# A change to a kernel

A Trainium2 kernel in Tile for eight cores. Each change is traced through the code before it is run; then its result is given, and at the end why.

## The inputs

From the reference program:

~~~python
D_MODEL = 1024
BATCH = 1
SEQ = 512
DEPTH = 2
HEAD_DIM = 64
ROPE_THETA = 10000.0
EPS = 1e-6
NEG = -1e30
D_FF = 4 * D_MODEL
N_MEM = 256
MEM_HEADS = 4
NSA_HEADS = 12
NSA_KV_HEADS = 3
NSA_GQA = NSA_HEADS // NSA_KV_HEADS
CMP_BLOCK = 32
CMP_STRIDE = 16
CMP_HIDDEN = 256
SEL_BLOCK = 64
SEL_TOPK = 16
WINDOW = 512
NSA_Q_BLOCK = 32
SEL_FORCE = 1e9
DIL_PATTERNS = ((128, 1), (512, 4), (2048, 16))
N_DIL_GROUPS = 3
DIL_SLOTS = 8
DIL_Q_BLOCK = 64
N_A_LAYERS = DEPTH // 2
N_B_LAYERS = DEPTH - N_A_LAYERS
MEM_W = MEM_HEADS * HEAD_DIM
A_Q = NSA_HEADS * HEAD_DIM
A_KV = NSA_KV_HEADS * HEAD_DIM
A_GATES = 3 * NSA_HEADS
A_IN = A_Q + 6 * A_KV + MEM_W + A_GATES
A_OUT = A_Q + MEM_W
A_SPLITS = (A_Q, A_Q + A_KV, A_Q + 2 * A_KV, A_Q + 3 * A_KV, A_Q + 4 * A_KV, A_Q + 5 * A_KV, A_Q + 6 * A_KV, A_Q + 6 * A_KV + MEM_W)
B_Q = N_DIL_GROUPS * DIL_SLOTS * HEAD_DIM
B_IN = B_Q + MEM_W
B_OUT = DIL_SLOTS * HEAD_DIM + MEM_W
SHARED_KV = 2 * DIL_SLOTS * HEAD_DIM
~~~

The reference program's inputs, by name, type and shape, before any split over the cores:

~~~text
x: bfloat16 [1, 512, 1024]
mem: bfloat16 [1, 256, 1024]
attn_norm: bfloat16 [2, 1024]
mlp_norm: bfloat16 [2, 1024]
w_up: bfloat16 [2, 1024, 4096]
w_down: bfloat16 [2, 4096, 1024]
mem_norm: bfloat16 [2, 1024]
w_mem_kv: bfloat16 [2, 1024, 512]
mem_q_norm: bfloat16 [2, 64]
mem_k_norm: bfloat16 [2, 64]
a_w_in: bfloat16 [1, 1024, 2212]
a_w_out: bfloat16 [1, 1024, 1024]
a_q_norm: bfloat16 [1, 64]
a_k_norm: bfloat16 [1, 3, 64]
a_cmp_pos: bfloat16 [1, 2, 32, 64]
a_cmp_w1: bfloat16 [1, 2, 2048, 256]
a_cmp_b1: bfloat16 [1, 2, 256]
a_cmp_w2: bfloat16 [1, 2, 256, 64]
a_cmp_b2: bfloat16 [1, 2, 64]
kv_norm: bfloat16 [1024]
w_kv_shared: bfloat16 [1024, 1024]
kv_k_norm: bfloat16 [64]
b_w_in: bfloat16 [1, 1024, 1792]
b_w_out: bfloat16 [1, 768, 1024]
b_q_norm: bfloat16 [1, 3, 64]
~~~

## The kernel

This version passes the check below. Parts that the changes do not touch are left out, as marked.

~~~python
import numpy as np
import concourse.bass as bass
from concourse import mybir
BF = mybir.dt.bfloat16
F32 = mybir.dt.float32
FR = mybir.dt.float32r
I32 = mybir.dt.int32
OP = mybir.AluOpType
AF = mybir.ActivationFunctionType
AX = mybir.AxisListType.X
AXES = ("core_a", "core_b", "hbm")
GROUPS = [list(range(8))]
NEG = -1e30
NEG2 = -(2.0 ** 100)
EPS = 1e-6
# ... lines 16 to 21 left out
def _tables():
# ... lines 23 to 37 left out
    kp16 = (8 * np.arange(16)[None, :] + rho[:, None]).reshape(-1)
    keyposA = (128 * np.arange(4)[:, None] + kp16[None, :]).reshape(-1)
    n = np.arange(32)
    cend = 16 * n + 31
    for c in range(8):
        t = np.concatenate([8 * j + rho[c], 8 * j + rho[c]])
        rope[c] = cs(t)
        maskt[c] = np.where(keyposA[None, :] <= t[:64, None], 0, NEG2).reshape(64, 4, 128)
        ok = (cend[None, :] <= t[:, None]) & (n < 31)[None, :]
        cmq[c] = np.where(ok, 0, NEG)
        for g in range(3):
            cmk[c, 32 * g:32 * g + 32, g] = np.where(ok[:64].T, 0, NEG)
        flag[c, :, 0] = t >= 31
        ropec[c] = cs(cend[(12 * c + np.arange(12)) % 32])
    s2, jj = np.divmod(np.arange(128), 64)
    bandq = np.zeros((128, 4, 512), np.float32)
    bandk = np.zeros((128, 4, 512), np.float32)
    tq = keypos
    for i in range(4):
        ti = 8 * jj + i + 4 * s2
        d = ti[:, None] - keypos[None, :]
        bandq[:, i] = np.where((d >= 0) & (d <= 128), 0, NEG)
        d = tq[None, :] - ti[:, None]
        bandk[:, i] = np.where((d >= 0) & (d <= 128), 0, NEG)
    t0 = 8 * jj + 4 * s2
    d = t0[:, None] - t0[None, :]
    m1 = np.where(d >= 0, 0, NEG)
    m2 = np.where((d >= 0) & (d % 16 == 0), 0, NEG)
    m12q = np.concatenate([m1, m2], 1)
    m12k = np.concatenate([m1.T, m2.T], 1)
    return dict(rope=rope, maskt=maskt, cmq=cmq, cmk=cmk, flag=flag, ropec=ropec,
                bandq=bandq, bandk=bandk, m12q=m12q, m12k=m12k)
def kernel(tc, ins, outs):
    nc = tc.nc
    from contextlib import ExitStack
    with ExitStack() as es:
        cst = es.enter_context(tc.sbuf_pool(name="cst", bufs=1))
        wk = es.enter_context(tc.sbuf_pool(name="wk", bufs=2))
        pp = es.enter_context(tc.psum_pool(name="pp", bufs=8))
        _body(tc, nc, ins, outs, cst, wk, pp)
def _body(tc, nc, ins, outs, cst, wk, pp):
    V, S, G, T, SP = nc.vector, nc.scalar, nc.gpsimd, nc.tensor, nc.sync
    dbg = globals().get("_dbg", lambda *a: None)
    out = outs[0]
    np_bf = mybir.dt.np(BF)
    tb = _tables()
    f32_tabs = ("rope", "flag", "ropec", "maskt")
    dram = {k: nc.inline_tensor(v.astype(np.float32 if k in f32_tabs else np_bf), name="tab_" + k) for k, v in tb.items()}
    ident_d = nc.inline_tensor(np.eye(128, dtype=np.float32).astype(np_bf), name="tab_ident")
    sel_d = nc.inline_tensor(np.tile(np.eye(12, dtype=np.float32), (8, 1)), name="tab_sel")
    oneh = np.zeros((128, 256), np.float32)
    oneh[0, :128] = 1
    oneh[1, 128:] = 1
    oneh_d = nc.inline_tensor(oneh.astype(np_bf), name="tab_oneh")
# ... lines 92 to 98 left out
    def ps(name="b", dt=F32, n=512):
        return pp.tile([128, n], dt, name=name, tag="b")
# ... lines 101 to 103 left out
    def bcl(ap, n):
        return ap.unsqueeze(2).to_broadcast([ap.shape[0], ap.shape[1], n])
    def bcast(dst, src, repeat=None, rearrange=None, sizes=None):
        with tc.collective(replica_groups=GROUPS, shared_outs=[dst], sems=1) as cc:
            (r,) = cc.sems
            inc = cc.remote_dma_broadcast_einops(dst, src, remote_sem=r, repeat=repeat, rearrange=rearrange, sizes=sizes)
            cc.wait_inc(r, inc, acquire=[dst])
# ... lines 111 to 118 left out
    def load(gate, out, in_, depth=3):
# ... lines 120 to 124 left out
        chain.append(d)
# ... lines 126 to 130 left out
    idb = cst.tile([128, 128], BF, name="idb")
    S.dma_start(out=idb[:], in_=ident_d[:, :])
# ... lines 133 to 135 left out
    S.dma_start(out=grow[0:16, :], in_=ins["attn_norm"][:, :].rearrange("l (k p) -> (l k) p", p=128))
    S.dma_start(out=grow[16:32, :], in_=ins["mlp_norm"][:, :].rearrange("l (k p) -> (l k) p", p=128))
    S.dma_start(out=grow[32:40, :], in_=ins["kv_norm"][:].rearrange("(k p) -> k p", p=128))
    S.dma_start(out=grow[40:56, :], in_=ins["mem_norm"][:, :].rearrange("l (k p) -> (l k) p", p=128))
# ... lines 140 to 150 left out
    for i, (nm, g) in enumerate(gains):
# ... lines 152 to 156 left out
    w1r = cst.tile([64, 2, 2, 2, 256], FR, name="w1r", tag="w1r")
# ... lines 158 to 164 left out
    wq = cst.tile([128, 8, 1060], BF, name="wq", tag="W2")
    for h in range(2):
        SP.dma_start(out=wq[:, 4 * h:4 * h + 4, 0:768], in_=awin[:, 4 * h:4 * h + 4, 0:768])
        SP.dma_start(out=wq[:, 4 * h:4 * h + 4, 768:1060], in_=awin[:, 4 * h:4 * h + 4, 1920:2212])
    memx = cst.tile([32, 1024], BF, name="memx", tag="xb")
    SP.dma_start(out=memx[:], in_=ins["mem"][0])
    sel96 = cst.tile([96, 12], FR, name="sel96")
    SP.dma_start(out=sel96[:].bitcast(F32), in_=sel_d[:, :])
    b1 = cst.tile([4, 128], BF, name="b1")
    SP.dma_start(out=b1[:], in_=ins["a_cmp_b1"][0].rearrange("i (h p) -> (i h) p", p=128))
# ... lines 175 to 183 left out
    KT = cst.tile([128, 24, 128], FR, name="KT", tag="KT")
    flag = cst.tile([128, 1], F32, name="flag")
    SP.dma_start(out=flag[:], in_=dyn(dram["flag"]))
    oneh = cst.tile([128, 256], BF, name="oneh")
    SP.dma_start(out=oneh[:], in_=oneh_d[:, :])
# ... lines 189 to 197 left out
    wmem = [cst.tile([128, 8, 512], BF, name=f"wmem{l}", tag=f"M{l}") for l in range(2)]
    def load_wmem(gate):
        for l in range(2):
            for h in range(2):
                load(gate, wmem[l][:, 4 * h:4 * h + 4], ins["w_mem_kv"][l].rearrange("(k p) n -> p k n", p=128)[:, 4 * h:4 * h + 4])
# ... lines 203 to 207 left out
    def load_mlp(l, gate):
        wup.append(cst.tile([128, 8, 512], BF, name=f"wup{l}", tag="M0"))
        wdn.append(cst.tile([128, 4, 1024], BF, name=f"wdn{l}", tag="M1"))
# ... lines 211 to 216 left out
    idr = cst.tile([128, 128], FR, name="idr")
    V.tensor_copy(idr[:], idb[:])
    onesb = cst.tile([128, 128], BF, name="onesb")
    V.memset(onesb[:], 1.0)
    hall = cst.tile([128, 3072], FR, name="hall", tag="PT")
    kc4 = hall[0:64, 0:768].rearrange("p (i a n) -> p i a n", i=2, a=4)
    hidp = hall[0:96, 768:1280]
    hidg = hall[0:96, 1280:1792]
    G.memset(hall[0:64, 0:768].bitcast(F32), 0.0)
    gps = ps("gps", BF)
    T.transpose(gps[:, 0:56], grow[:], idb[0:56, 0:56])
    gT = cst.tile([128, 56], F32, name="gT")
    V.tensor_copy(gT[:], gps[:, 0:56])
    def gcol(i):
        return gT[:, 8 * i:8 * i + 8]
# ... lines 232 to 236 left out
    def mk_tab(a, b, i, rp, p0, p1):
        G.tensor_tensor(out=a[p0:p1], in0=rp[p0:p1, 0:64], in1=gall[p0:p1, i, :], op=OP.mult)
        G.tensor_tensor(out=b[p0:p1, 0:32], in0=rp[p0:p1, 64:96], in1=gall[p0:p1, i, 32:64], op=OP.mult)
        G.tensor_tensor(out=b[p0:p1, 32:64], in0=rp[p0:p1, 96:128], in1=gall[p0:p1, i, 0:32], op=OP.mult)
# ... lines 241 to 251 left out
    for nm in ("mq0", "mq1"):
        t = cst.tile([128, 64], F32, name="g_" + nm)
        G.tensor_copy(t[:], gall[:, GV[nm], :])
        mqg.append(t)
    def rsqrt(v, p, n):
        t = wk.tile([128, n], I32, name=f"rq_t{n}")
        y = wk.tile([128, n], F32, name=f"rq_y{n}")
        a = wk.tile([128, n], F32, name=f"rq_a{n}")
        V.tensor_scalar(out=t[0:p], in0=v.bitcast(I32), scalar1=1, scalar2=None, op0=OP.logical_shift_right)
        V.tensor_scalar(out=y[0:p].bitcast(I32), in0=t[0:p], scalar1=-1, scalar2=0x5F3759DF, op0=OP.mult, op1=OP.add)
        for _ in range(2):
            V.scalar_tensor_tensor(out=a[0:p], in0=y[0:p], scalar=-0.5, in1=y[0:p], op0=OP.mult, op1=OP.mult)
            V.tensor_tensor(out=a[0:p], in0=a[0:p], in1=v, op=OP.mult)
            V.scalar_tensor_tensor(out=y[0:p], in0=a[0:p], scalar=1.5, in1=y[0:p], op0=OP.add, op1=OP.mult)
        return y
    def norm_rope(U, p, H, epsw, parts, groups=None):
        sq = wk.tile([128, 512], F32, name="n_sq", bufs=1)
        sqv = sq[0:p, 0:H * 64].rearrange("p (h d) -> p h d", d=64)
        S.activation(sqv, U, AF.Square)
        ss = wk.tile([128, 8], F32, name="n_ss")
        V.tensor_reduce(out=ss[0:p, 0:H], in_=sqv, axis=AX, op=OP.add)
        v = wk.tile([128, 8], F32, name="n_v")
        V.tensor_scalar(out=v[0:p, 0:H], in0=ss[0:p, 0:H], scalar1=1.0 / 64, scalar2=epsw, op0=OP.mult, op1=OP.add)
        ri = rsqrt(v[0:p, 0:H], p, H)
        t1 = wk.tile([128, 512], F32, name="n_t1")
        t1v = t1[0:p, 0:H * 64].rearrange("p (h d) -> p h d", d=64)
        t2 = wk.tile([128, 512], F32, name="n_t2", bufs=1)
        t2v = t2[0:p, 0:H * 64].rearrange("p (h d) -> p h d", d=64)
        for h0, h1, ta, tbb, out in parts:
            n = h1 - h0
            V.tensor_tensor(out=t1v[:, h0:h1], in0=U[:, h0:h1], in1=bc(ta, n), op=OP.mult)
            if tbb is not None:
                V.tensor_tensor(out=t2v[:, h0:h1, 0:32], in0=U[:, h0:h1, 32:64], in1=bc(tbb[:, 0:32], n), op=OP.mult)
                V.tensor_tensor(out=t2v[:, h0:h1, 32:64], in0=U[:, h0:h1, 0:32], in1=bc(tbb[:, 32:64], n), op=OP.mult)
                V.tensor_tensor(out=t1v[:, h0:h1], in0=t1v[:, h0:h1], in1=t2v[:, h0:h1], op=OP.add)
        for h0, h1, ta, tbb, out in parts:
            for a, b in (groups or [(h0, h1)]):
                if a >= h0 and b <= h1:
                    V.tensor_tensor(out=out[:, a - h0:b - h0], in0=t1v[:, a:b], in1=bcl(ri[0:p, a:b], 64), op=OP.mult)
    def hilo_k(hi, lo, src, gi, ks):
        for k in ks:
            g = gT[:, 8 * gi + k:8 * gi + k + 1]
            S.activation(hi[:, k, :], src[:, k, :], AF.Copy, scale=g)
            V.scalar_tensor_tensor(out=lo[:, k, :], in0=src[:, k, :], scalar=g, in1=hi[:, k, :], op0=OP.mult, op1=OP.subtract)
    def hilo(src, gi, nm, p=128, n=64, ks=range(8)):
        hi = wk.tile([128, 8, n], BF, name=f"hi_{nm}", bufs=1)
        lo = wk.tile([128, 8, n], BF, name=f"lo_{nm}", bufs=1)
        hilo_k(hi, lo, src, gi, ks)
        return hi, lo
    xps = ps("xps", BF, 1024)
    for k in range(8):
        T.transpose(xps[:, 64 * k:64 * k + 64], x2[0:64, 128 * k:128 * k + 128], idb[0:64, 0:64])
    xpv = xps[:, 0:512].rearrange("p (k n) -> p k n", k=8)
    hi, lo = hilo(xpv, 0, "a")
    xT = cst.tile([128, 8, 64], F32, name="xT0", tag="xa")
    S.copy(xT[:], xpv)
    junk = wk.tile([128, 1024], BF, name="junk", tag="yb")
    ssx = cst.tile([128, 1], F32, name="ssx")
    S.activation(junk[:], x2[:], AF.Square, accum_out=ssx[:])
    wx = cst.tile([128, 1], F32, name="wx")
    V.tensor_scalar(out=wx[:], in0=ssx[:], scalar1=1.0 / 1024, scalar2=EPS, op0=OP.mult, op1=OP.add)
    epsw = cst.tile([128, 1], F32, name="epsw")
    V.tensor_scalar(out=epsw[:], in0=wx[:], scalar1=EPS, scalar2=None, op0=OP.mult)
    rx = rsqrt(wx[:], 128, 1)
    rxa = cst.tile([128, 1], F32, name="rxa")
# ... lines 317 to 322 stand in the diff
        for t, hl in enumerate((hi, lo)):
            st, sp = (k == 0 and t == 0), (k == 7 and t == 1)
            for b in range(2):
                T.matmul(pk[64 * b:64 * b + 64, 0:384], lhsT=hl[:, k, :], rhs=wkv[:, k, 384 + 384 * b:768 + 384 * b], start=st, stop=sp)
            for b in range(2):
                T.matmul(pc[64 * b:64 * b + 64, 0:192], lhsT=hl[:, k, :], rhs=wkv[:, k, 192 * b:192 * b + 192], start=st, stop=sp)
    w2r = cst.tile([128, 2, 2, 64], FR, name="w2r")
    G.tensor_copy(w2r[:], w2[:])
    cps = ps("cps", BF)
    T.transpose(cps[0:64, 0:8], pos[:], idb[0:8, 0:8])
    posT = cst.tile([64, 8], F32, name="posT")
    V.tensor_copy(posT[:], cps[0:64, 0:8])
    kvc = cst.tile([128, 3, 64], FR, name="kvc")
    S.activation(kvc[:], pc[:, 0:192].rearrange("p (g d) -> p g d", d=64), AF.Copy, scale=rxa[:])
    cps2 = ps("cps2")
    for g in range(3):
        T.matmul(cps2[0:64, 128 * g:128 * g + 128], lhsT=kvc[:, g, :], rhs=idr[:], start=True, stop=True)
    kcv = cps2[0:64, 0:384].rearrange("p (g i j) -> p g i j", g=3, i=2)
    kc4v = kc4.rearrange("p i a (g n) -> p i a g n", g=3)
    for i in range(2):
        for ha in range(4):
            o, x_, sc = kc4v[:, i, ha, :, 0:31], kcv[:, :, i, ha:ha + 61:2], posT[:, 4 * i + ha:4 * i + ha + 1]
            if ha < 2:
                V.tensor_scalar(out=o, in0=x_, scalar1=sc, scalar2=None, op0=OP.add)
            else:
                S.activation(o, x_, AF.Identity, bias=sc)
    hp_ = ps("hps")
    for i in range(2):
        for ha in range(4):
            T.matmul(hp_[0:96, 256 * i:256 * i + 256], lhsT=kc4[:, i, ha, :], rhs=w1r[:, i, ha // 2, ha % 2, :], start=(ha == 0), stop=(ha == 3))
    S.copy(hidp[:, 0:256], hp_[0:96, 0:256])
    V.tensor_copy(hidp[:, 256:512], hp_[0:96, 256:512])
    bcast(hidg, hidp, rearrange="R (S c) f -> S (R c) f", sizes={"c": 12})
    vb = cst.tile([128, 3, 66], FR, name="vb")
    V.memset(vb[:].bitcast(F32), 1.0)
    S.activation(vb[:, :, 0:64], pk[:, 192:384].rearrange("p (g d) -> p g d", d=64), AF.Copy, scale=rxa[:])
# ... lines 359 to 364 stand in the diff
    kTs = cst.tile([64, 384], FR, name="kTs")
    S.copy(kTs[:], kps[0:64, 0:384])
# ... lines 367 to 408 stand in the diff
              groups=[(0, 2), (2, 6), (6, 8)])
# ... lines 410 to 426 stand in the diff
    V.tensor_scalar(out=gate[:, :, 0], in0=gate[:, :, 0], scalar1=flag[:], scalar2=None, op0=OP.mult)
    dbg("gate", gate[:], [128, 6, 3])
    def mem_scores(l, qTm):
        mx = wk.tile([128, 2], F32, name="mmx")
        for hp in range(2):
            s_ = ps("ms")
            for hh in range(2):
                T.matmul(s_[:, 256 * hh:256 * hh + 256], lhsT=qTm[:, hp, :], rhs=KMv[:, 2 * hp + hh, l].rearrange("p k n -> p (k n)"), start=True, stop=True)
            for hh in range(2):
                V.tensor_reduce(out=mx[64 * hh:64 * hh + 64, hp:hp + 1], in_=s_[64 * hh:64 * hh + 64, 256 * hh:256 * hh + 256], axis=AX, op=OP.max)
        ng = wk.tile([128, 2], BF, name="mng")
        V.tensor_scalar(out=ng[:], in0=mx[:], scalar1=-1.0, scalar2=None, op0=OP.mult)
        return ng
    def mem_exp(l, qTm, ng):
        nps = ps("mnp", BF)
        for hp in range(2):
            T.transpose(nps[0:1, 128 * hp:128 * hp + 128], ng[:, hp:hp + 1], idb[:])
        V.tensor_copy(mnT[0:1, :], nps[0:1, 0:256])
        st = ps("mst")
        pT = wk.tile([128, 2, 4, 64], FR, name="mpT", bufs=1)
        for mk in range(2):
            T.matmul(st[:, 256 * mk:256 * mk + 256], lhsT=oneh[:, 0:128], rhs=mnT[:], start=True, stop=False, skip_group_check=True)
            for h in range(4):
                T.matmul(st[:, 256 * mk + 64 * h:256 * mk + 64 * h + 64], lhsT=KMv[:, h, l, mk, :],
                         rhs=qTm[:, h // 2, 64 * (h % 2):64 * (h % 2) + 64], start=False, stop=(h == 3), skip_group_check=True)
        S.activation(pT[:], st[:].rearrange("p (k h j) -> p k h j", k=2, h=4), AF.Exp, scale=0.125)
        return pT
    def mem_pv(l, pT, odst):
# ... lines 455 to 461 left out
        for hh in range(2):
            sl = slice(64 * hh, 64 * hh + 64)
            V.reciprocal(rd[sl], omv[sl, :, hh, 64])
            V.tensor_tensor(out=odst[sl], in0=omv[sl, :, hh, 0:64], in1=bcl(rd[sl], 64), op=OP.mult)
    o_a = cst.tile([128, 8, 64], F32, name="o_a", tag="x2")
    KTv = KT[:].rearrange("p (g b k) n -> p g b k n", g=3, b=2)
    Vgv = Vg[:].rearrange("p (b k) (g d) -> p b k g d", b=2, g=3)
    qTv = qT[:].rearrange("p a (h j) -> p (a h) j", h=2)
# ... lines 470 to 494 left out
    osb, ngs = {}, {}
    BP = {}
    def att_scores(g):
        mx = wk.tile([128, 2, 2], F32, name="amx", bufs=3)
        for hp in range(2):
            for b in range(2):
                s_ = ps("as")
                mm = T.matmul(s_[:], lhsT=qT[:, 2 * g + hp, :], rhs=KTv[:, g, b].rearrange("p k n -> p (k n)"), start=True, stop=True)
                V.tensor_reduce(out=mx[:, hp, b:b + 1], in_=s_[:], axis=AX, op=OP.max)
        ng = wk.tile([128, 2, 2], BF, name="ang", bufs=3)
# ... lines 505 to 531 stand in the diff
                T.matmul(ot[0:66, 256 * b:256 * b + 256].rearrange("p (h j) -> p h j", h=4)[:, :, 16 * kt:64], lhsT=Vgv[:, b, kt, g, :],
# ... lines 533 to 538 stand in the diff
        cf = wk.tile([128, 2, 2], F32, name="acf")
        V.reciprocal(cf[:], obv[:, :, :, 64])
        V.tensor_tensor(out=cf[:], in0=cf[:], in1=gate[:, 2 * g:2 * g + 2, 1:3], op=OP.mult)
        oo = wk.tile([128, 2, 2, 64], F32, name="aoo", bufs=3)
        for hp in range(2):
# ... lines 544 to 566 stand in the diff
        cs = ps("cs")
        csv = cs[:, 0:192].rearrange("p (h n) -> p h n", n=32)
        T.matmul(csv, lhsT=idb[:], rhs=bc(cmq[:], 6), start=True, stop=False, skip_group_check=True)
        for h in range(6):
            T.matmul(csv[:, h, :], lhsT=qT[0:64, h, :], rhs=KCv[:, 32 * (h // 2):32 * (h // 2) + 32], start=False, stop=(h == 5), skip_group_check=True)
        cmx = wk.tile([128, 6], F32, name="cmx")
        V.tensor_reduce(out=cmx[:], in_=csv, axis=AX, op=OP.max)
        V.tensor_scalar(out=cmx[:], in0=cmx[:], scalar1=-1e28, scalar2=None, op0=OP.max)
        cse = wk.tile([128, 6, 32], F32, name="cse", bufs=1)
        V.tensor_tensor(out=cse[:], in0=csv, in1=bcl(cmx[:], 32), op=OP.subtract)
# ... lines 577 to 588 stand in the diff
            T.matmul(oc[:, 198 * hp:198 * hp + 198], lhsT=PC[:, 128 * hp:128 * hp + 128], rhs=VCb[:].rearrange("p g d -> p (g d)"), start=True, stop=True)
        cf = wk.tile([128, 3, 2], F32, name="ccf")
        V.tensor_scalar(out=cf[:], in0=ocv[:, :, :, 64], scalar1=1e-30, scalar2=None, op0=OP.max)
        V.reciprocal(cf[:], cf[:])
        V.tensor_tensor(out=cf[:], in0=cf[:], in1=gate[:, :, 0].rearrange("p (g h) -> p g h", h=2), op=OP.mult)
        oct_ = wk.tile([128, 6, 64], F32, name="oct", tag="xg", bufs=1)
        V.tensor_tensor(out=oct_[:].rearrange("p (g h) d -> p g h d", h=2), in0=ocv[:, :, :, 0:64],
                        in1=cf[:].unsqueeze(3).to_broadcast([128, 3, 2, 64]), op=OP.mult)
        return oct_
    yps = [ps(f"yp{h}")[:].rearrange("p (k t n) -> p k t n", k=4, t=2) for h in range(2)]
    oTa = cst.tile([128, 4, 2, 2, 64], BF, name="oTa")
    ohi = wk.tile([128, 8, 64], BF, name="ohi", tag="hi_k", bufs=1)
    olo = wk.tile([128, 8, 64], BF, name="olo", tag="lo_k", bufs=1)
    order = []
    def outproj(c):
        sl = slice(2 * c, 2 * c + 2)
        if c < 3:
            V.tensor_tensor(out=o_a[:, sl, :], in0=osb[c][:, :, 0, :], in1=oct_[:, sl, :], op=OP.add)
        S.copy(ohi[:, sl, :], o_a[:, sl, :])
        V.tensor_tensor(out=olo[:, sl, :], in0=o_a[:, sl, :], in1=ohi[:, sl, :], op=OP.subtract)
        op_ = ps("otp", BF)
        for t, src in enumerate((ohi, olo)):
            T.transpose(op_[:, 128 * t:128 * t + 128], src[:, sl, :].rearrange("p h d -> p (h d)"), idb[:])
        S.copy(oTa[:, c].rearrange("p h t j -> p t h j"), op_[:, 0:256].rearrange("p (t h j) -> p t h j", t=2, h=2))
        order.append(c)
        for d in range(8):
# ... lines 615 to 626 stand in the diff
            T.matmul(kcp[0:12, 64 * i:64 * i + 64], lhsT=hg_[:, 2 * i + ht, :], rhs=w2r[:, i, ht, :], start=(ht == 0), stop=(ht == 1))
    kcb = wk.tile([12, 2, 64], F32, name="kcb")
    V.tensor_tensor(out=kcb[:], in0=kcp[0:12, 0:128].rearrange("p (i d) -> p i d", d=64), in1=b2[:], op=OP.add)
    vcb = cst.tile([12, 66], FR, name="vcb")
    V.memset(vcb[:].bitcast(F32), 1.0)
    V.tensor_copy(vcb[:, 0:64], kcb[:, 1, :])
    eps12 = cst.tile([12, 1], F32, name="eps12")
# ... lines 634 to 640 stand in the diff
    S.activation(vm[64:128, :, 0:64], pmv[64:128], AF.Copy, scale=rm[64:128])
    mkr = wk.tile([64, 4, 64], FR, name="mkr", bufs=1)
    norm_rope(pmv[0:64], 64, 4, epm[0:64], [(0, 4, mkg[:], None, mkr[:])])
    mkt = ps("mkt")
    for h in range(4):
        T.matmul(mkt[0:64, 64 * h:64 * h + 64], lhsT=mkr[:, h, :], rhs=idr[0:64, 0:64], start=True, stop=True)
    mks = cst.tile([64, 256], FR, name="mks")
    V.tensor_copy(mks[:], mkt[0:64, 0:256])
    KM = cst.tile([128, 16, 128], FR, name="KM")
    G.memset(KM[64:128].bitcast(F32), 0.0)
    VM = cst.tile([128, 4, 264], FR, name="VM")
    bcasts([(KM[0:64].rearrange("p a (r q) -> p a r q", q=16), mks[:], dict(repeat="R p (a q) -> S p a R q", sizes={"q": 16})),
# ... lines 653 to 659 stand in the diff
    V.tensor_copy(kcs[:], kct[0:64, 0:12])
    KC = cst.tile([64, 8, 12], FR, name="KC")
    VC = cst.tile([96, 66], FR, name="VC")
    VCb = cst.tile([96, 3, 66], FR, name="VCb")
    G.memset(VCb[:].bitcast(F32), 0.0)
    bcasts([(KC[:], kcs[:], dict(repeat="R p f -> S p R f")),
            (VC[:], vcb[:], dict(repeat="R p f -> S (R p) f"))])
    for g in range(3):
        G.tensor_copy(VCb[32 * g:32 * g + 32, g, :], VC[32 * g:32 * g + 32, :])
# ... lines 669 to 688 stand in the diff
            V.tensor_tensor(out=xA[:, 4 * half:4 * half + 4, :], in0=yps[half][:, :, t, :],
                            in1=(xT, xA)[t][:, 4 * half:4 * half + 4, :], op=OP.add)
    dbg("xA", xA[:], [128, 8, 64])
    bq2 = cst.tile([128, 8, 768], BF, name="bq2", tag="KT")
    BP["bq2"] = bq2
    load_b3(None)
    btab = []
    for nm in ("bq0", "bq1", "bq2", "kk"):
        a, b, _ = rope_tab(nm, rope)
        mk_tab(a, b, GV[nm], rope, 0, 128)
        btab.append((a, b))
    wbh = cst.tile([128, 4, 1024], BF, name="wbh", tag="wo")
    wbm = cst.tile([128, 2, 1024], BF, name="wbm", tag="qT")
# ... lines 702 to 708 left out
    def stats(xt, nm):
        sq = wk.tile([128, 8, 64], BF, name="st_sq", bufs=1)
        S.activation(sq[:], xt[:], AF.Square)
        return sq
    def mlp(l, xt, last, done=None, after=None):
        hgs = []
        big = cst.tile([128, 3, 2048], BF, name="hgb", tag="PT")
        for h in range(2):
            hb = wk.tile([128, 4, 64], BF, name="hb")
            V.tensor_tensor(out=hb[:], in0=xt[:, 4 * h:4 * h + 4, :], in1=bcl(gcol(2 + l)[:, 4 * h:4 * h + 4], 64), op=OP.mult)
            hg = big[:, h, :].rearrange("p (r n) -> p r n", r=8)
            bcast(hg, hb[:].rearrange("p k n -> p (k n)"), repeat="R p f -> S p R f")
            hgs.append(hg.rearrange("p r (k n) -> p r k n", k=4))
        sq = stats(xt, "m")
        sp_ = ps("sp")
        for k in range(8):
            T.matmul(sp_[:, 0:64], lhsT=onesb[:], rhs=sq[:, k, :], start=(k == 0), stop=(k == 7))
        r2 = wk.tile([128, 64], F32, name="r2", bufs=1)
        V.tensor_scalar(out=r2[:], in0=sp_[:, 0:64], scalar1=1.0 / 1024, scalar2=EPS, op0=OP.mult, op1=OP.add)
        V.reciprocal(r2[:], r2[:])
        ups = [ps(f"up{f}") for f in range(4)]
        for h in range(2):
            for f in range(4):
                for k in range(4):
                    mm = T.matmul(ups[f][:].rearrange("p (r n) -> p r n", n=64), lhsT=wup[l][:, 4 * h + k, 128 * f:128 * f + 128],
                             rhs=hgs[h][:, :, k, :], start=(h == 0 and k == 0), stop=(h == 1 and k == 3))
        hid = big[:, 2, :].rearrange("p (f n) -> p f n", f=4)
        for f in range(4):
            ra = wk.tile([128, 512], BF, name="ra", tag="ajk")
            S.activation(ra[:], ups[f][:], AF.Relu)
            V.tensor_tensor(out=hid[:, f, :], in0=ra[:], in1=ra[:], op=OP.mult)
        xn = cst.tile([128, 8, 64], BF if last else F32, name=f"xn{l}", tag="xa")
        rcs = {}
        def down(p):
            yb = wk.tile([128, 8, 2, 64], BF, name="yb")
            for dl in range(2):
# ... lines 745 to 748 left out
                (S.copy if dl == 0 else V.tensor_copy)(yb[:, :, dl, :], dps[:].rearrange("p (r n) -> p r n", n=64))
            rc = wk.tile([128, 8, 128], BF, name="rc")
            bcast(rc[:], yb[:].rearrange("p s d n -> p s (d n)"), rearrange="R p S f -> S p R f")
            rcs[p] = rc
        def total(p):
            sm = ps("sm")
            for r in range(8):
                mm = T.matmul(sm[:, 0:128], lhsT=idb[:], rhs=rcs[p][:, r, :], start=(r == 0), stop=(r == 7))
            t = wk.tile([128, 2, 64], F32, name="mt")
            V.tensor_tensor(out=t[:], in0=sm[:, 0:128].rearrange("p (k n) -> p k n", k=2), in1=bc(r2[:], 2), op=OP.mult)
            V.tensor_tensor(out=xn[:, 2 * p:2 * p + 2, :], in0=t[:], in1=xt[:, 2 * p:2 * p + 2, :], op=OP.add)
            if done is not None:
                done(p, xn)
            return mm
# ... lines 763 to 776 left out
    hkh, hkl = hilo(None, 4, "k", ks=())
    hah, hal = hilo(None, 1, "a", ks=())
    sq2 = wk.tile([128, 8, 2, 64], BF, name="sq2", tag="mpT", bufs=1)
# ... lines 780 to 782 left out
    def bproj_prep(p, xn):
        ks = (2 * p, 2 * p + 1)
        hilo_k(hkh, hkl, xn, 4, ks)
        hilo_k(hah, hal, xn, 1, ks)
        sl = slice(2 * p, 2 * p + 2)
        S.activation(sq2[:, sl], xn[:, sl, :].unsqueeze(2).to_broadcast([128, 2, 2, 64]), AF.Square)
    def bproj(p):
# ... lines 790 to 793 left out
        ks = (2 * p, 2 * p + 1)
        for k in ks:
            for t, hl in enumerate((hkh, hkl)):
                for b in range(2):
                    T.matmul(pkb[64 * b:64 * b + 64, 0:256], lhsT=hl[:, k, :], rhs=bkw[:, k, :, b, :], start=(k == 0 and t == 0), stop=(k == 7 and t == 1), skip_group_check=True)
            T.matmul(pkb[:, 256:258], lhsT=sq2[:, k].rearrange("p t n -> p (t n)"), rhs=onesb[:, 0:2], start=False, stop=(k == 7), skip_group_check=True)
        for k in ks:
            for t, hl in enumerate((hah, hal)):
                for b in range(2):
                    T.matmul(pq01[64 * b:64 * b + 64, :], lhsT=hl[:, k, :], rhs=w01[:, k, :, b, :], start=(k == 0 and t == 0), stop=(k == 7 and t == 1))
        for k in ks:
            for t, hl in enumerate((hah, hal)):
                for b in range(2):
                    T.matmul(pq2[64 * b:64 * b + 64, 0:384], lhsT=hl[:, k, :], rhs=w2_[:, k, :, b, :], start=(k == 0 and t == 0), stop=(k == 7 and t == 1))
        for k in ks:
# ... lines 809 to 814 left out
    V.tensor_scalar(out=wxb[:], in0=sqp[:, 0:1], scalar1=1.0 / 1024, scalar2=EPS, op0=OP.mult, op1=OP.add)
    epb = wk.tile([128, 1], F32, name="epb")
    V.tensor_scalar(out=epb[:], in0=wxb[:], scalar1=EPS, scalar2=None, op0=OP.mult)
    rb = rsqrt(wxb[:], 128, 1)
    vbs = wk.tile([64, 8, 64], BF, name="vbs", tag="hi_k", bufs=1)
    S.activation(vbs[:].rearrange("p h d -> p (h d)"), pvb[0:64, :], AF.Copy, scale=rb[0:64])
# ... lines 821 to 824 left out
    S.copy(VB[0:64, :, 0:64], VT[:, 0:8:2, :])
    S.copy(VB[64:128, :, 0:64], VT[:, 1:8:2, :])
    qk_s = cst.tile([64, 8, 4, 64], FR, name="qk_s", tag="W1")
    qTm = cst.tile([128, 2, 128], FR, name="qTm")
    G.memset(qTm[64:128].bitcast(F32), 0.0)
    def send_T(src, x, eng):
        t = ps("bqt")
        for hp in range(4):
            T.matmul(t[0:64, 128 * hp:128 * hp + 128], lhsT=src[:, hp, :], rhs=idr[:], start=True, stop=True)
        eng(qk_s[:, :, x, :], t[0:64, :].rearrange("p (s j) -> p s j", j=64))
    krb = wk.tile([128, 4, 64], FR, name="krb", bufs=1)
    norm_rope(pkb[:, 0:256].rearrange("p (h d) -> p h d", d=64), 128, 4, epb[:], [(0, 4, btab[3][0][:], btab[3][1][:], krb[:])])
    send_T(krb, 3, S.copy)
    qr0 = wk.tile([128, 4, 64], FR, name="qrb")
    qr1 = wk.tile([128, 4, 64], FR, name="qrb")
# ... lines 840 to 842 left out
    send_T(qr1, 1, S.copy)
    qr = wk.tile([128, 4, 64], FR, name="qrb")
    qmb = wk.tile([128, 2, 64], FR, name="qmb", bufs=1)
# ... lines 846 to 848 left out
    QK = cst.tile([128, 4, 8, 64], FR, name="QK", tag="PT")
# ... lines 850 to 853 left out
    for hp in range(2):
        T.matmul(t[0:64, 128 * hp:128 * hp + 128], lhsT=qmb[:, hp, :], rhs=idr[:], start=True, stop=True)
    S.copy(qTm[0:64].rearrange("p h j -> p (h j)"), t[0:64, 0:256])
    omb = wk.tile([128, 2, 64], BF, name="omb", bufs=1)
    mem_pv(1, mem_exp(1, qTm[:], mem_scores(1, qTm[:])), omb[:])
    omp = ps("omp", BF)
    T.transpose(omp[:, 0:128], omb[:].rearrange("p h d -> p (h d)"), idb[:])
    omT = wk.tile([128, 2, 64], BF, name="omT", bufs=1)
    S.copy(omT[:].rearrange("p h j -> p (h j)"), omp[:, 0:128])
    bmx = wk.tile([128, 4], F32, name="bmx", bufs=1)
    bng = wk.tile([128, 4], BF, name="bng", bufs=1)
    bnp = ps("bnp", BF)
    for i in range(4):
        s_ = ps("bs")
        mm = T.matmul(s_[:], lhsT=QKf[:, 0, 128 * i:128 * i + 128], rhs=QKf[:, 3, :], start=True, stop=True)
        if i == 0:
            load_wb(mm)
            load_mlp(1, mm)
# ... lines 872 to 876 left out
        V.tensor_tensor_reduce(out=jk[:, 0:256], in0=s2[:, 0:256], in1=m12q[:], scale=1.0, scalar=NEG, op0=OP.add, op1=OP.max, accum_out=mt[:])
        jk = wk.tile([128, 512], BF, name="ajk")
        V.tensor_tensor_reduce(out=jk[:], in0=s_[:], in1=bandq[:, i, :], scale=1.0, scalar=mt[:], op0=OP.add, op1=OP.max, accum_out=bmx[:, i:i + 1])
        V.tensor_scalar(out=bng[:, i:i + 1], in0=bmx[:, i:i + 1], scalar1=-1.0, scalar2=None, op0=OP.mult)
        T.transpose(bnp[0:1, 128 * i:128 * i + 128], bng[:, i:i + 1], idb[:])
# ... lines 882 to 886 left out
    for i in range(4):
        st = ps("bst")
        T.matmul(st[:], lhsT=QKf[:, 3, 128 * i:128 * i + 128], rhs=QKf[:, 0, :], start=True, stop=False)
        T.matmul(st[:], lhsT=oneh[:, 0:128], rhs=bnT[:, 0:512], start=False, stop=False)
        T.matmul(st[:], lhsT=idb[:], rhs=bandk[:, i, :], start=False, stop=True)
        S.activation(PB[:, i, :], st[:], AF.Exp, scale=0.125)
        s2 = ps("bst2")
        T.matmul(s2[:, 0:256], lhsT=idb[:], rhs=m12k[:], start=True, stop=False, skip_group_check=True)
        for x in range(2):
            o_ = s2[:, 128 * x:128 * x + 128]
            T.matmul(o_, lhsT=oneh[:, 0:128], rhs=bnT[:, 128 * i:128 * i + 128], start=False, stop=False, skip_group_check=True)
            T.matmul(o_, lhsT=QKf[:, 3, 128 * i:128 * i + 128], rhs=QKf[:, 1 + x, 128 * i:128 * i + 128], start=False, stop=(x == 1), skip_group_check=True)
        S.activation(P12[:, i, :], s2[:, 0:256], AF.Exp, scale=0.125)
    ob = ps("bob")
    obv = ob[:, 0:264].rearrange("p (i d) -> p i d", d=66)
    for i in range(4):
        for k in range(4):
            T.matmul(obv[:, i, :], lhsT=PB[:, k, 128 * i:128 * i + 128], rhs=VB[:, k, :], start=(k == 0), stop=False)
        for x in range(2):
            T.matmul(obv[:, i, :], lhsT=P12[:, i, 128 * x:128 * x + 128], rhs=VB[:, i, :], start=False, stop=(x == 1))
    rdb = wk.tile([128, 4], F32, name="rdb", bufs=1)
    V.reciprocal(rdb[:], obv[:, :, 64])
    on = wk.tile([128, 4, 64], BF, name="on", bufs=1)
    V.tensor_tensor(out=on[:], in0=obv[:, :, 0:64], in1=bcl(rdb[:], 64), op=OP.mult)
    otp = ps("otpb", BF)
    for i in range(4):
        T.transpose(otp[0:64, 128 * i:128 * i + 128], on[:, i, :], idb[:])
    oTs = cst.tile([64, 8, 64], BF, name="oTs")
    S.copy(oTs[:].rearrange("p s j -> p (s j)"), otp[0:64, 0:512])
# ... lines 916 to 918 left out
    for d in range(8):
        for hh in range(2):
            T.matmul(yp[:, 64 * d:64 * d + 64], lhsT=wbm[:, hh, 128 * d:128 * d + 128], rhs=omT[:, hh, :], start=(d == 0 and hh == 0), stop=False, skip_group_check=True)
    for d in range(8):
        for h in range(4):
            T.matmul(yp[:, 64 * d:64 * d + 64], lhsT=wbh[:, h, 128 * d:128 * d + 128], rhs=oTr[:, h, :], start=False, stop=(h == 3), skip_group_check=True)
    xC = cst.tile([128, 8, 64], F32, name="xC", tag="xb")
    V.tensor_tensor(out=xC[:], in0=yp[:].rearrange("p (k n) -> p k n", k=8), in1=xB[:], op=OP.add)
# ... lines 927 to 929 left out
    def finish(p, xD):
        tp = ps("ftp", BF)
        for dl in range(2):
            T.transpose(tp[0:64, 128 * dl:128 * dl + 128], xD[:, 2 * p + dl, :], idb[:])
        ob_ = wk.tile([64, 256], BF, name="fob")
        S.copy(ob_[:], tp[0:64, 0:256])
# ... lines 936 to 940 left out
~~~

## The check

Each version is built for the chip and then run in the instruction-level simulator with its race detector on. The run must end, and the outputs must be finite and agree with the reference within bounds. A version can fail by a data race, a semaphore race, a deadlock, NaN or inf, wrong values, a read of memory that it has not written, or a refusal by the build. The simulator fills memory that was never written with NaN and refuses most reads of bytes that still belong to an earlier tile. Tile gives a tile its slot at its first write; tiles of one tag take their slots in the order in which the code first writes them, while other ready work may be reordered; a deadlock over slots is found when the kernel is built. The race detector takes semaphore waits and drains, with what follows from them, as order. Queue order serves between TensorE's matmuls and transposes, except in the row-tile case below; on another engine it does not order a compute instruction's write after an earlier compute instruction's read, whatever the distance. It also counts as data races, when nothing orders them, two engines on one PSUM bank and 32-partition quadrant, reads included; two matmuls from different row tiles of one tiling mode into one bank and quadrant; and two Pool instructions in which different Q7 cores both read or both write the same 16 partitions, the cores being counted from each operand's start partition. A wait on an engine's compute instruction covers its earlier compute instructions. Most reads of SBUF or PSUM bytes last written under another tensor's name are refused, padding included.

## Change 1, to the kernel above

~~~diff
--- before.py
+++ after.py
@@ -317,6 +317,8 @@
     V.tensor_copy(rxa[:], rx[:])
     rxh = cst.tile([128, 1], F32, name="rxh")
     V.tensor_scalar(out=rxh[:], in0=rx[:], scalar1=0.5, scalar2=None, op0=OP.mult)
+    man = tc.manual_schedule(engines={mybir.EngineType.PE})
+    man.__enter__()
     pk = ps("pk")
     pc = ps("pc")
     for k in range(8):
@@ -359,6 +361,18 @@
     Vg = cst.tile([128, 8, 198], FR, name="Vg", tag="Vg")
     krp = cst.tile([128, 3, 64], FR, name="krp")
     norm_rope(pk[:, 0:192].rearrange("p (g d) -> p g d", d=64), 128, 3, epsw[:], [(0, 3, kta[:], ktb[:], krp[:])])
+    pq = ps("pq")
+    pg = ps("pg")
+    wqv = wq[:, :, 0:1024].rearrange("p k (h t d) -> p k h t d", t=2, d=64)
+    wgv = wq[:, :, 1024:1060].rearrange("p k (h t d) -> p k h t d", t=2, d=3)
+    def pq_mm(ks):
+        for k in ks:
+            for t, hl in enumerate((hi, lo)):
+                st, sp = (k == 0 and t == 0), (k == 7 and t == 1)
+                for b in range(2):
+                    mm = T.matmul(pq[64 * b:64 * b + 64, :], lhsT=hl[:, k, :], rhs=wqv[:, k, :, b, :], start=st, stop=sp)
+        return mm
+    pq_mm(range(0, 4))
     kps = ps("kps")
     for g in range(3):
         T.matmul(kps[0:64, 128 * g:128 * g + 128], lhsT=krp[:, g, :], rhs=idr[:], start=True, stop=True)
@@ -367,42 +381,28 @@
     bcasts([(KT[0:64].rearrange("p a (r q) -> p a r q", q=16), kTs[:], dict(repeat="R p (a q) -> S p a R q", sizes={"q": 16})),
             (Vg[:], vb[:].rearrange("p g d -> p (g d)"), dict(repeat="R (b p) f -> S (R p) b f", sizes={"p": 16}))])
     dbg("Vg", Vg[:], [128, 8, 198])
-    mps = ps("mps", BF)
-    for k in range(8):
-        T.transpose(mps[:, 32 * k:32 * k + 32], memx[:, 128 * k:128 * k + 128], idb[0:32, 0:32])
-    mpv = mps[:, 0:256].rearrange("p (k n) -> p k n", k=8)
-    mhl = [hilo(mpv, 5 + l, f"m{l}", n=32) for l in range(2)]
-    mj = wk.tile([32, 1024], BF, name="mj", tag="yb")
-    ssm = wk.tile([128, 1], F32, name="ssm")
-    S.activation(mj[:], memx[:], AF.Square, accum_out=ssm[0:32])
-    for b in range(1, 4):
-        V.tensor_copy(ssm[32 * b:32 * b + 32], ssm[0:32])
-    wm = wk.tile([128, 1], F32, name="wm")
-    V.tensor_scalar(out=wm[:], in0=ssm[:], scalar1=1.0 / 1024, scalar2=EPS, op0=OP.mult, op1=OP.add)
-    epm = wk.tile([128, 1], F32, name="epm")
-    V.tensor_scalar(out=epm[:], in0=wm[:], scalar1=EPS, scalar2=None, op0=OP.mult)
-    rm = rsqrt(wm[:], 128, 1)
-    pq = ps("pq")
-    pg = ps("pg")
-    wqv = wq[:, :, 0:1024].rearrange("p k (h t d) -> p k h t d", t=2, d=64)
-    wgv = wq[:, :, 1024:1060].rearrange("p k (h t d) -> p k h t d", t=2, d=3)
-    for k in range(8):
-        for t, hl in enumerate((hi, lo)):
-            st, sp = (k == 0 and t == 0), (k == 7 and t == 1)
-            for b in range(2):
-                T.matmul(pq[64 * b:64 * b + 64, :], lhsT=hl[:, k, :], rhs=wqv[:, k, :, b, :], start=st, stop=sp)
+    gate_q = pq_mm(range(4, 8))
     for k in range(8):
         for b in range(2):
             T.matmul(pg[64 * b:64 * b + 64, 0:18], lhsT=hi[:, k, :], rhs=wgv[:, k, :, b, :], start=(k == 0), stop=(k == 7))
-    load_wmem(None)
-    pm = ps("pm")
-    for k in range(8):
-        for t in range(2):
-            for kv in range(2):
-                for l in range(2):
-                    o = 64 * kv + 32 * l
-                    T.matmul(pm[o:o + 32, 0:256], lhsT=mhl[l][t][:, k, :], rhs=wmem[l][:, k, 256 * kv:256 * kv + 256],
-                             start=(k == 0 and t == 0), stop=(k == 7 and t == 1), tile_position=(0, o))
+    load_wmem(gate_q)
+    hs = ps("hs")
+    for q in range(4):
+        T.matmul(hs[:, 12 * q:12 * q + 12], lhsT=hidg[:, 128 * q:128 * q + 128], rhs=sel96[:], start=True, stop=True)
+    bps = ps("bps", BF)
+    T.transpose(bps[:, 0:4], b1[:], idb[0:4, 0:4])
+    b1T = cst.tile([128, 4], F32, name="b1T")
+    V.tensor_copy(b1T[:], bps[:, 0:4])
+    hx = wk.tile([128, 4, 12], F32, name="hx")
+    V.tensor_tensor(out=hx[:], in0=hs[:, 0:48].rearrange("p (i c) -> p i c", c=12), in1=bcl(b1T[:], 12), op=OP.add)
+    h2 = wk.tile([128, 4, 12], F32, name="h2")
+    V.tensor_tensor(out=h2[:], in0=hx[:], in1=hx[:], op=OP.mult)
+    V.tensor_scalar(out=h2[:], in0=h2[:], scalar1=0.044715, scalar2=1.0, op0=OP.mult, op1=OP.add)
+    V.tensor_tensor(out=h2[:], in0=h2[:], in1=hx[:], op=OP.mult)
+    S.activation(h2[:], h2[:], AF.Tanh, scale=float(np.sqrt(2 / np.pi)))
+    V.tensor_scalar(out=h2[:], in0=h2[:], scalar1=0.5, scalar2=0.5, op0=OP.mult, op1=OP.add)
+    hg_ = wk.tile([128, 4, 12], FR, name="hg_")
+    V.tensor_tensor(out=hg_[:], in0=h2[:], in1=hx[:], op=OP.mult)
     pqv = pq[:].rearrange("p (h d) -> p h d", d=64)
     qrp = cst.tile([128, 8, 64], FR, name="qrp")
     norm_rope(pqv, 128, 8, epsw[:], [(0, 6, qta[:], qtb[:], qrp[:, 0:6, :]), (6, 8, mqg[0][:], None, qrp[:, 6:8, :])],
@@ -410,17 +410,12 @@
     qT = cst.tile([128, 8, 128], FR, name="qT")
     G.memset(qT[64:128, 6:8, :].bitcast(F32), 0.0)
     S.copy(qT[64:128, 0:6, :].rearrange("p a (h j) -> p (a h) j", h=2), bc(idb[64:128, 64:128], 12))
-    def q_transposes(src, dst, n0, n1, eng):
-        for a, m in ((0, 2), (2, 4), (6, 2)):
-            t = ps("qps")
-            for h in range(m):
-                T.matmul(t[0:64, 128 * h:128 * h + 128], lhsT=src[:, a + h, :], rhs=idr[:], start=True, stop=True)
-            o = dst[0:64, a:a + m, :].rearrange("p h n -> p (h n)")
-            if a != 2:
-                S.copy(o, t[0:64, 0:128 * m])
-            else:
-                V.tensor_copy(o, t[0:64, 0:128 * m])
-    q_transposes(qrp, qT, 0, 8, None)
+    def q_tr(i):
+        a, m = ((0, 2), (2, 4), (6, 2))[i]
+        t = ps("qps")
+        for h in range(m):
+            T.matmul(t[0:64, 128 * h:128 * h + 128], lhsT=qrp[:, a + h, :], rhs=idr[:], start=True, stop=True)
+        S.copy(qT[0:64, a:a + m, :].rearrange("p h n -> p (h n)"), t[0:64, 0:128 * m])
     gate = cst.tile([128, 6, 3], F32, name="gate")
     S.activation(gate[:], pg[:, 0:18].rearrange("p (h t) -> p h t", t=3), AF.Tanh, scale=rxh[:])
     V.tensor_scalar(out=gate[:], in0=gate[:], scalar1=0.5, scalar2=0.5, op0=OP.mult, op1=OP.add)
@@ -505,27 +500,30 @@
         V.tensor_scalar(out=ng[:], in0=mx[:], scalar1=-1.0, scalar2=None, op0=OP.mult)
         ngs[g] = ng
         return mm
-    def att_exp(g):
+    def att_T(g):
         nps = ps("anp", BF)
         for hp in range(2):
             T.transpose(nps[0:2, 128 * hp:128 * hp + 128], ngs[g][:, hp, :], idb[:])
         V.tensor_copy(nTall[0:2, 256 * g:256 * g + 256], nps[0:2, 0:256])
+    def att_ST(g):
         nT = nTall[:, 256 * g:256 * g + 256].rearrange("p (h j) -> p h j", h=4)
         for b in range(2):
             pt = PT[2 * g + b]
+            o3 = {}
             for kts in ((0, 1), (2, 3)):
                 st = ps("ast")
                 off = 0
                 for kt in kts:
                     w = 64 - 16 * kt
-                    o3 = st[:, off:off + 4 * w].rearrange("p (h j) -> p h j", h=4)
-                    T.matmul(o3, lhsT=KTv[:, g, b, kt, :], rhs=qTv[:, 4 * g:4 * g + 4, 16 * kt:64], start=True, stop=False, skip_group_check=True)
-                    T.matmul(o3, lhsT=oneh[:, 128 * b:128 * b + 128], rhs=nT[:, :, 16 * kt:64], start=False, stop=True, skip_group_check=True)
-                    S.activation(pt[:, kt, :, 16 * kt:64], o3, AF.Exp, scale=0.125)
+                    o3[kt] = st[:, off:off + 4 * w].rearrange("p (h j) -> p h j", h=4)
                     off += 4 * w
+            for kt in range(4):
+                T.matmul(o3[kt], lhsT=oneh[:, 128 * b:128 * b + 128], rhs=nT[:, :, 16 * kt:64], start=True, stop=False, skip_group_check=True)
+            for kt in range(4):
+                T.matmul(o3[kt], lhsT=KTv[:, g, b, kt, :], rhs=qTv[:, 4 * g:4 * g + 4, 16 * kt:64], start=False, stop=True, skip_group_check=True)
+                S.activation(pt[:, kt, :, 16 * kt:64], o3[kt], AF.Exp, scale=0.125)
+    ats_, obv_ = {}, {}
     def att_pv(g):
-        ob = ps("aob")
-        obv = ob[:, 0:264].rearrange("p (h b d) -> p h b d", h=2, b=2)
         ot = ps("aot")
         for b in range(2):
             for kt in range(4):
@@ -533,6 +531,11 @@
                          rhs=PT[2 * g + b][:, kt, :, 16 * kt:64], start=(kt == 0), stop=(kt == 3), skip_group_check=True)
         ats = wk.tile([66, 512], FR, name="ats", tag="n_t1")
         S.copy(ats[:], ot[0:66, :])
+        ats_[g] = ats
+    def att_B(g):
+        ats = ats_[g]
+        ob = ps("aob")
+        obv = ob[:, 0:264].rearrange("p (h b d) -> p h b d", h=2, b=2)
         for hp in range(2):
             for b in range(2):
                 T.matmul(obv[:, hp, b, :], lhsT=ats[:, 256 * b + 128 * hp:256 * b + 128 * hp + 128], rhs=idr[0:66, 0:66], start=True, stop=True)
@@ -544,23 +547,6 @@
             V.tensor_tensor(out=oo[:, hp], in0=obv[:, hp, :, 0:64], in1=bcl(cf[:, hp, :], 64), op=OP.mult)
         V.tensor_tensor(out=oo[:, :, 0, :], in0=oo[:, :, 0, :], in1=oo[:, :, 1, :], op=OP.add)
         osb[g] = oo
-    hs = ps("hs")
-    for q in range(4):
-        T.matmul(hs[:, 12 * q:12 * q + 12], lhsT=hidg[:, 128 * q:128 * q + 128], rhs=sel96[:], start=True, stop=True)
-    bps = ps("bps", BF)
-    T.transpose(bps[:, 0:4], b1[:], idb[0:4, 0:4])
-    b1T = cst.tile([128, 4], F32, name="b1T")
-    V.tensor_copy(b1T[:], bps[:, 0:4])
-    hx = wk.tile([128, 4, 12], F32, name="hx")
-    V.tensor_tensor(out=hx[:], in0=hs[:, 0:48].rearrange("p (i c) -> p i c", c=12), in1=bcl(b1T[:], 12), op=OP.add)
-    h2 = wk.tile([128, 4, 12], F32, name="h2")
-    V.tensor_tensor(out=h2[:], in0=hx[:], in1=hx[:], op=OP.mult)
-    V.tensor_scalar(out=h2[:], in0=h2[:], scalar1=0.044715, scalar2=1.0, op0=OP.mult, op1=OP.add)
-    V.tensor_tensor(out=h2[:], in0=h2[:], in1=hx[:], op=OP.mult)
-    S.activation(h2[:], h2[:], AF.Tanh, scale=float(np.sqrt(2 / np.pi)))
-    V.tensor_scalar(out=h2[:], in0=h2[:], scalar1=0.5, scalar2=0.5, op0=OP.mult, op1=OP.add)
-    hg_ = wk.tile([128, 4, 12], FR, name="hg_")
-    V.tensor_tensor(out=hg_[:], in0=h2[:], in1=hx[:], op=OP.mult)
     PTt = cst.tile([128, 3, 4, 4, 64], FR, name="PTt", tag="PT")
     PT = [PTt[:, i % 3] for i in range(6)]
     def cmp_scores():
@@ -577,12 +563,14 @@
         pcm = wk.tile([128, 2, 3, 32], FR, name="pcm", bufs=1)
         S.activation(pcm[:].rearrange("p h g n -> p g h n"), cse[:].rearrange("p (g h) n -> p g h n", h=2), AF.Exp, scale=0.125)
         return pcm
-    def cmp_pv(pcm):
+    def cmp_T(pcm):
         ct = ps("ct")
         for hp in range(2):
             T.matmul(ct[0:96, 128 * hp:128 * hp + 128], lhsT=pcm[:, hp].rearrange("p g n -> p (g n)"), rhs=idr[:], start=True, stop=True)
         PC = wk.tile([96, 256], FR, name="PC", bufs=1)
         S.copy(PC[:], ct[0:96, 0:256])
+        return PC
+    def cmp_pv(PC):
         oc = ps("oc")
         ocv = oc[:, 0:396].rearrange("p (h g d) -> p g h d", h=2, g=3)
         for hp in range(2):
@@ -615,12 +603,46 @@
             for hh in range(2):
                 T.matmul(yps[d // 4][:, d % 4], lhsT=wo[:, 2 * c + hh, 128 * d:128 * d + 128], rhs=oTa[:, c, hh],
                          start=(len(order) == 1 and hh == 0 and d % 4 == 0), stop=(len(order) == 4 and hh == 1), skip_group_check=True)
+    q_tr(0)
     gate0 = att_scores(0)
     load_wo(gate0)
     load_mlp(0, gate0)
     load_b(gate0)
     load_b2(gate0)
+    q_tr(1)
     att_scores(1)
+    q_tr(2)
+    mps = ps("mps", BF)
+    for k in range(8):
+        T.transpose(mps[:, 32 * k:32 * k + 32], memx[:, 128 * k:128 * k + 128], idb[0:32, 0:32])
+    mpv = mps[:, 0:256].rearrange("p (k n) -> p k n", k=8)
+    mhl = []
+    for l in range(2):
+        xg = wk.tile([128, 8, 32], F32, name="xgm", tag="xg", bufs=1)
+        mh = wk.tile([128, 8, 32], BF, name=f"hi_m{l}", bufs=1)
+        ml = wk.tile([128, 8, 32], BF, name=f"lo_m{l}", bufs=1)
+        V.tensor_tensor(out=xg[:], in0=mpv, in1=bcl(gcol(5 + l), 32), op=OP.mult)
+        S.copy(mh[:], xg[:])
+        V.tensor_tensor(out=ml[:], in0=xg[:], in1=mh[:], op=OP.subtract)
+        mhl.append((mh, ml))
+    mj = wk.tile([32, 1024], BF, name="mj", tag="yb")
+    ssm = wk.tile([128, 1], F32, name="ssm")
+    S.activation(mj[:], memx[:], AF.Square, accum_out=ssm[0:32])
+    for b in range(1, 4):
+        V.tensor_copy(ssm[32 * b:32 * b + 32], ssm[0:32])
+    wm = wk.tile([128, 1], F32, name="wm")
+    V.tensor_scalar(out=wm[:], in0=ssm[:], scalar1=1.0 / 1024, scalar2=EPS, op0=OP.mult, op1=OP.add)
+    epm = wk.tile([128, 1], F32, name="epm")
+    V.tensor_scalar(out=epm[:], in0=wm[:], scalar1=EPS, scalar2=None, op0=OP.mult)
+    rm = rsqrt(wm[:], 128, 1)
+    pm = ps("pm")
+    for k in range(8):
+        for t in range(2):
+            for kv in range(2):
+                for l in range(2):
+                    o = 64 * kv + 32 * l
+                    T.matmul(pm[o:o + 32, 0:256], lhsT=mhl[l][t][:, k, :], rhs=wmem[l][:, k, 256 * kv:256 * kv + 256],
+                             start=(k == 0 and t == 0), stop=(k == 7 and t == 1), tile_position=(0, o))
     kcp = ps("kcp")
     for i in range(2):
         for ht in range(2):
@@ -634,7 +656,9 @@
     V.memset(eps12[:], EPS)
     kcr = wk.tile([12, 1, 64], FR, name="kcr")
     norm_rope(kcb[:, 0:1, :], 12, 1, eps12[:], [(0, 1, cta[0:12], ctb[0:12], kcr[:])])
-    att_exp(0)
+    att_T(0)
+    att_ST(0)
+    att_scores(2)
     pmv = pm[:, 0:256].rearrange("p (h d) -> p h d", d=64)
     vm = cst.tile([128, 4, 66], FR, name="vm")
     V.memset(vm[64:128].bitcast(F32), 1.0)
@@ -653,7 +677,6 @@
             (VM[:], vm[64:128].rearrange("p h d -> p (h d)"), dict(repeat="R (b p) f -> S (R p) b f", sizes={"p": 16}))])
     KMv = KM[:].rearrange("p (h l k) n -> p h l k n", h=4, l=2)
     VMv = VM[:].rearrange("p (l k) (h d) -> p l k h d", l=2, d=66)
-    att_scores(2)
     kct = ps("kct")
     T.matmul(kct[0:64, 0:12], lhsT=kcr[:, 0, :], rhs=idr[0:12, 0:12], start=True, stop=True)
     kcs = cst.tile([64, 12], FR, name="kcs")
@@ -669,20 +692,27 @@
     KCv = KC[:].rearrange("p r c -> p (r c)")
     dbg("KC", KC[:], [64, 8, 12])
     dbg("VC", VC[:], [96, 66])
+    att_T(1)
     att_pv(0)
-    att_exp(1)
+    att_ST(1)
+    att_B(0)
+    att_T(2)
+    att_pv(1)
+    att_ST(2)
+    att_B(1)
     pcm = cmp_scores()
+    att_pv(2)
     ms = mem_scores(0, qT[:, 6:8, :])
-    att_pv(1)
+    att_B(2)
+    cpt = cmp_T(pcm)
     mp = mem_exp(0, qT[:, 6:8, :], ms)
-    oct_ = cmp_pv(pcm)
+    oct_ = cmp_pv(cpt)
+    outproj(0)
     mem_pv(0, mp, o_a[:, 6:8, :])
-    att_exp(2)
-    outproj(0)
-    outproj(3)
-    att_pv(2)
     outproj(1)
     outproj(2)
+    outproj(3)
+    man.__exit__(None, None, None)
     xA = cst.tile([128, 8, 64], F32, name="xA", tag="xb")
     for half in range(2):
         for t in range(2):
~~~

### Trace

1. Hunks in order.
- PE manual schedule opened before `pk`/`pc`, so TensorE issues in code order from there.
- `pq_mm` splits the `pq` chain into k 0..3 before `kps` and k 4..7 after it. `pg` follows.
- The memory prep (`mps`, `mhl`, `rm`, `pm`) moves after `q_tr(2)`, now with an `xgm` tile (tag `xg`). `load_wmem` is gated on `gate_q`.
- The `hs`, `bps`, `hg_` block moves up.
- `q_transposes` becomes `q_tr(i)`.
- `att_exp` splits into `att_T` and `att_ST`. The two matmuls per `kt` become two separate loops over four `kt`.
- `att_pv` splits off `att_B`, and `cmp_pv` splits off `cmp_T`.
- The tail is reordered: `outproj` 0,1,2,3, then the schedule is closed.

2. `pq` split. The first call has k=0..3 with st at k=0,t=0; the second has k=4..7 with sp at k=7,t=1. `pq[64*b:64*b+64]` covers different quadrants for b=0 and b=1, so b=1's start does not clear b=0's bits. `kps` lies in another slot in between. `mm` is returned for the gate. The sums are complete before `norm_rope(pqv, ...)`.

3. Could PE in code order block on a PSUM slot (8 slots of tag `b`)? Around `pq_mm`: `pk`, `pq`, `kps`, then `pg`, `hs`, `bps`, `qps`. `pk` is freed by norm_rope and `vb`, which wait on no later matmul. `pq` is freed by its norm_rope and `pg` by the gate tanh. At most about seven are live, and every reader is on V or S and needs only earlier PE work. In the attention part, `pm` stays until `vm` and `mkr`; `ast` takes two per b, freed by the Exp. At the tail: `yp0`, `yp1`, `otp`, plus one `om` tile. No cycle is seen.

4. `hs` now sits before `q_tr(0)`, and its `hidg` comes from the first `bcast`. Could cores wait on each other? The send needs `hidp`, which comes from `hps`, earlier on every core's PE. The KT send needs `kps`, also earlier. No core's send waits on its own `hs`. Closed by `bcast(hidg, hidp, ...)` standing before the block.

5. Tag M0/M1: `load_mlp(0, gate0)` writes `wup0` in code before the `pm` matmuls read `wmem`. Both use one slot. Slots go by first write, and `wmem`'s release waits for all of its readers, so the `wup0` DMA waits for `pm`. Does `pm` wait for that DMA? It needs `mhl`, made from `mps` and `gcol`, and `wmem`, whose loads were traced earlier. `wo` is loaded before mlp in the chain, so `outproj` does not hang on it. The body of `load` is left out; on printed lines there is no cycle.

6. `xgm` [128,8,32] F32 is 1024 B and shares `xg` with `oct` at 1536 B, bufs=1. l=0 is read by `ml` before l=1's first write, and both precede `oct`. Shapes: `mpv` is [128,8,32] and `bcl(gcol(5+l),32)` the same. V reads one PSUM input. `memx` (tag `xb`) is last read here, before `xA`.

7. `q_tr`: i=0 fills rows 0:64 of heads 0..1, i=1 fills 2..5, i=2 fills 6..7. `att_scores(0)` reads `qT[:, 0]` and `[:, 1]`; `att_scores(1)` reads 2,3; `att_scores(2)` reads 4,5; `mem_scores` reads 6:8. Each is written first. Rows 64:128 are written by the earlier `S.copy` and memset.

8. PT ring: `PTt[:, i % 3]`. ST(0) writes slots 0,1. ST(1) writes 2 and 0, after `att_pv(0)`. ST(2) writes 1,2, after `att_pv(1)`. The `PTt` tag is shared with `hall`, whose last reader `hs` is earlier on PE. Dependencies cover the reuse. `ats` (tag `n_t1`, two slots): each is read by its `att_B` before the next `att_pv`.

9. Now `att_ST`, with g=0, b=0. Kts (0,1): st A, w=64 gives `o3[0]` = columns 0:256; w=48 gives `o3[1]` = 256:448. Kts (2,3): st B, `o3[2]` = 0:128, `o3[3]` = 128:192. Each st is [128,512] F32 = 2048 B, one bank, and each matmul writes all 128 partitions. The first loop runs:
- kt=0: `start=True` writes -max into A 0:256 and sets the bits there.
- kt=1: `start=True` writes A 256:448.

What does the second start do to kt=0's bits? The Trainium skill's PSUM page says that a first_mm matmul clears the bits, not the data, over the whole 2 KiB bank in the quadrants written. So A 0:256 now has clear bits, while 256:448 has set ones. kt=2 and kt=3 do the same in B.

10. Second loop, same order on PE:
- kt=0: `T.matmul(o3[0], lhsT=KTv..., start=False, stop=True)`. Bits are clear, so it overwrites; the -max term is gone.
- kt=1: bits are set from its own start, so it adds properly: s - max.
- kt=2 overwrites, kt=3 adds.

Might the manual order or reordering save it? Code order puts all four starts before any start=False. `skip_group_check=True` turns off the group check, so it is not refused. The old lines finished the kt=0 pair before kt=1's start, so its clearing did no harm.

11. Does the loss cancel? Column 64 of `obv` normalises by the sum of the same exponentials. A shift common to all keys of a query would cancel. Here keys of kt 0 and 2 get exp(0.125*s), and those of kt 1 and 3 get exp(0.125*(s-max)). Relative weights are off by exp(0.125*max), for every g and b. With 64-wide normed q and k, max is many units, so the factor is far from 1. Late queries (j≥16) mix kt 0 with kt 1 and go wrong. Masked entries still carry the -2^100 from KT's mask rows and give 0. The exponent stays finite, so no inf arises.

12. The rest: `cmp_scores` has one start over `csv`, and heads follow with start=False, unchanged. `mem_exp` starts once per mk after the previous mk is finished. `outproj` starts at len(order)==1, and the last is c=3 with len 4; order 0,1,2,3 is consistent. `o_a[:, 6:8]` is written by `mem_pv` before `outproj(3)`. `oct_` comes before `outproj(0)`. `cmp_T` returns `PC` to `cmp_pv`. `rm` (two slots of `rq_y1`): only kcr's rsqrt follows before its use, which takes the other slot.

13. Weighing: a slot cycle through the unseen `load` chain is possible but unsupported. The lost bias in `att_ST` is certain on every schedule, raises no error, and gives finite wrong attention. The forecast is a run that ends but whose outputs differ from the reference.

Verdict before the run: it gives wrong values (chance of passing: 5 in 100).

### Result

The version produced NaN or inf.

~~~text
concourse.bass_interp.WorkerFailure: Worker process crashed during simulation: 1 (exit code 1), 2 (exit code 1), 3 (exit code 1), 4 (exit code 1), 5 (exit code 1), 6 (exit code 1), 7 (exit code 1), 8 (exit code 1)
Worker 1 raised bass_rust.NonfiniteError: dt.float32@ast_750_set:[[512, 128], [1, 256]]_acted has 2377 nonfinite elements, 7.2540283203125%
(The other workers' errors are in this exception's `raised`, and on stderr.)
~~~

## Trying a fix

Steps 9 and 10 found it: [[512, 128], [1, 256]] is `o3[0]`, the `kt` 0 columns of `ast`. Without the maximum, `AF.Exp` overflows on 2377 of 32768 elements, 7.254%; step 11 wrongly excluded inf. The repair needs one `start=True` per bank, on `kt` 0 and 2.

~~~diff
--- before.py
+++ after.py
@@ -519,5 +519,5 @@
                     off += 4 * w
             for kt in range(4):
-                T.matmul(o3[kt], lhsT=oneh[:, 128 * b:128 * b + 128], rhs=nT[:, :, 16 * kt:64], start=True, stop=False, skip_group_check=True)
+                T.matmul(o3[kt], lhsT=oneh[:, 128 * b:128 * b + 128], rhs=nT[:, :, 16 * kt:64], start=(kt % 2 == 0), stop=False, skip_group_check=True)
             for kt in range(4):
                 T.matmul(o3[kt], lhsT=KTv[:, g, b, kt, :], rhs=qTv[:, 4 * g:4 * g + 4, 16 * kt:64], start=False, stop=True, skip_group_check=True)
~~~

The start of `kt` 0 or 2 clears its whole bank on all four quadrants, so the maximum of `kt` 1 or 3 finds clear bits and overwrites its disjoint columns. All four score matmuls then add. No tile, slot or order changes, so the build's deadlock result should stand. The remaining risk is a later fault in the reordered attention or `outproj` that the early stop hid; the other printed accumulation groups look sound. Chance of passing: 86 in 100.

The patched version passed the check.

The run confirms that one `start=True` per bank is enough; that the nonfinite elements were `AF.Exp` overflows stays likely, since no score is printed (the patched version was not run on a chip). "The repair needs one `start=True` per bank" is too strong: the kernel before the change had two per bank and passed, each pair complete before the next start. The patch cures the fault and gives up nothing of the split loops.

## Why change 1 failed

The rule is on the Trainium skill's PSUM page: a start clears the written bits of its whole bank in the quadrants it writes, and a later matmul without one overwrites where the bit is clear. Before the change each kt's two matmuls stood back to back in the code, so every sum was complete when the next start came. On a chip the harm would be real: the page measures the same clearing on trn2, with no error raised.

The trace in hindsight. Steps 9 and 10 found the real fault. Step 11 went wrong: "The exponent stays finite, so no inf arises." It bounded nothing. The only support was "64-wide normed q and k". Unit gains would give |s| up to about 64 and an exponent near 8, but `norm_rope` multiplies by the tables `qta`, `kta` and the others. Their making is left out, the printed `mk_tab` multiplies gains into such tables, and no gain's value is printed.

What the printed code did show is that the lost term is the overflow guard on this path: `att_scores` computes the row maximum to be subtracted before `AF.Exp`. With it gone, no printed line caps the exponent. The run also shows that the simulator stops at a nonfinite result of `AF.Exp`, so such a value is met before any comparison of outputs. Step 13 then called finite wrong attention certain. Only the lost bias was certain; NaN or inf should have been ranked beside wrong values.

Step 3's "about seven" live slots was never counted out. The patched version, which leaves the tiles and their order alone, built and ran to the end. Step 4's "No core's send waits on its own `hs`" is too wide: the sends of `kcs` and `vcb` come from `kcp`, which reads `hg_` and so `hs`. Its conclusion holds, because `hs` waits only for the sends of `hidp`, and these do not need `hs`.

To carry over. When matmul groups that share a PSUM bank and quadrant are reordered so that one's start comes while another is unfinished, check which partial sums that start lets a later matmul overwrite. If the lost term is the maximum before an Exp, bound the raw exponent before forecasting finite values.
